# A change to a kernel

A Trainium2 kernel in raw Bass. Each change is traced through the code before it is run; then its result is given, and at the end why.

## The inputs

From the reference program:

~~~python
D_MODEL = 2048
BATCH = 1
SEQ = 256
DEPTH = 1
HEAD_DIM = 128
N_HEADS = D_MODEL // HEAD_DIM
MIX_W = N_HEADS * HEAD_DIM
A_HEADS = 3 * N_HEADS // 8
C_HEADS = N_HEADS // 4
B_HEADS = N_HEADS - A_HEADS - C_HEADS
A_W = A_HEADS * HEAD_DIM
B_W = B_HEADS * HEAD_DIM
C_W = C_HEADS * HEAD_DIM
DIL_PATTERNS = ((128, 1), (512, 4), (2048, 16))
BAND_BLK = 128
NSA_KV = 2
NSA_GROUP = B_HEADS // NSA_KV
KV_W = NSA_KV * HEAD_DIM
CMP_LEN = 32
CMP_STRIDE = 16
SLC_LEN = 64
SLC_TOPN = 8
NSA_WINDOW = 512
FORCE = 1e4
MOBA_BLK = 256
MOBA_TOPK = 3
GATHER_QBLK = 16
REL_BUCKETS = 32
REL_MAX_DIST = 1024
PEER_HEADS = 8
PEER_NKEYS = 128
PEER_EXPERTS = PEER_NKEYS * PEER_NKEYS
PEER_DQ = 256
PEER_TOPK = 16
PEER_TOKBLK = 128
PLE_DIM = 256
EPS = 1e-6
PROJ_SPLITS = (A_W, A_W, A_W, B_W, KV_W, KV_W, KV_W, KV_W, KV_W, KV_W, 3 * B_HEADS, C_W, C_W, C_W)
PROJ_COLS = sum(PROJ_SPLITS)
PROJ_BOUNDS = tuple(int(c) for c in np.cumsum(PROJ_SPLITS)[:-1])
_drawn_inputs = setup_inputs
def setup_inputs(seed: int = 0) -> dict:
    key = jax.random.key(seed)
    k = jax.random.split(key, 20)
    f32 = jnp.float32
    def nrm(kk, shape, scale):
        return jax.random.normal(kk, shape, f32) * scale
    return {
        'x': nrm(k[0], (BATCH, SEQ, D_MODEL), 1.0),
        'p': nrm(k[1], (DEPTH, BATCH, SEQ, PLE_DIM), 1.0),
        'ln_mix': 1.0 + nrm(k[2], (DEPTH, D_MODEL), 0.02),
        'w_in': nrm(k[3], (DEPTH, D_MODEL, PROJ_COLS), D_MODEL ** -0.5),
        'cmp_wk': nrm(k[4], (DEPTH, CMP_LEN, HEAD_DIM, HEAD_DIM), (CMP_LEN * HEAD_DIM) ** -0.5),
        'cmp_wv': nrm(k[5], (DEPTH, CMP_LEN, HEAD_DIM, HEAD_DIM), (CMP_LEN * HEAD_DIM) ** -0.5),
        'cmp_pos': nrm(k[6], (DEPTH, CMP_LEN, HEAD_DIM), 0.1),
        'out_norm': 1.0 + nrm(k[7], (DEPTH, MIX_W), 0.02),
        'w_out': nrm(k[8], (DEPTH, MIX_W, D_MODEL), MIX_W ** -0.5),
        'rel_bias': nrm(k[9], (REL_BUCKETS, N_HEADS), 0.5),
        'ln_ffn': 1.0 + nrm(k[10], (DEPTH, D_MODEL), 0.02),
        'peer_wq': nrm(k[11], (DEPTH, D_MODEL, PEER_HEADS * PEER_DQ), D_MODEL ** -0.5),
        'peer_keys': nrm(k[12], (DEPTH, PEER_HEADS, 2, PEER_NKEYS, PEER_DQ // 2), (PEER_DQ // 2) ** -0.5),
        'peer_u': nrm(k[13], (DEPTH, PEER_EXPERTS, D_MODEL), D_MODEL ** -0.5),
        'peer_v': nrm(k[14], (DEPTH, PEER_EXPERTS, D_MODEL), PEER_HEADS ** -0.5),
        'ln_ple': 1.0 + nrm(k[15], (DEPTH, D_MODEL), 0.02),
        'ple_gate': nrm(k[16], (DEPTH, D_MODEL, D_MODEL), D_MODEL ** -0.5),
        'ple_proj': nrm(k[17], (DEPTH, PLE_DIM, D_MODEL), PLE_DIM ** -0.5),
        'ln_final': 1.0 + nrm(k[18], (D_MODEL,), 0.02),
    }
def setup_inputs(seed=0):
    import zlib
    import numpy as np
    out = dict(_drawn_inputs(seed))
    spreads = {}
    factors = {'out_norm': 2.83, 'ln_ffn': 8.617, 'ln_ple': 64.0, 'ln_final': 8.126}
    for name, (base, spread) in spreads.items():
        noise = np.random.default_rng([zlib.crc32(name.encode()), seed]).standard_normal(out[name].shape)
        drawn = base * np.exp(spread * noise) if base else spread * noise
        out[name] = __import__('jax').numpy.asarray(drawn.astype(out[name].dtype))
    for name, factor in factors.items():
        out[name] = (out[name] * factor).astype(out[name].dtype)
    return out
~~~

## The kernel

This version passes the check below. Parts that the changes do not touch are left out, as marked.

~~~python
import math
import numpy as np
import concourse.bass as bass
from concourse import mybir
SEQ, D, HD = 256, 2048, 128
P = 128
TT = SEQ // P
KT = D // P
A_H, B_H, C_H, KV = 6, 6, 4, 2
NH = A_H + B_H + C_H
GROUP = B_H // KV
GATES = 3 * B_H
CMP_LEN, CMP_STRIDE = 32, 16
NCMP = (SEQ - CMP_LEN) // CMP_STRIDE + 1
NCMP0 = (P - CMP_LEN) // CMP_STRIDE + 1
PEER_H, NKEYS, TOPK = 8, 128, 16
# ... lines 17 to 31 left out
IN_ORDER = [KC // 2, VC // 2, *range(QB // 2, KC // 2), KS // 2, VS // 2, KW // 2, VW // 2,
            *[(u + 2 * n) // 2 for n in range(A_H // 2) for u in (QA, KA, VA)],
            QC // 2, KCC // 2, QC // 2 + 1, KCC // 2 + 1, VCC // 2, VCC // 2 + 1]
AT_GROUP = {g: n for n, g in enumerate(IN_ORDER)}
Q_UNIT = [*range(QA, QA + A_H), *range(QB, QB + B_H), *range(QC, QC + C_H)]
SQ_UNIT = [*range(KA, KA + A_H), *range(KS, KS + B_H), *range(KCC, KCC + C_H)]
CHUNK_K, CHUNK_C = 8, 256
WQ_K, WQ_RING = 4, 8
RING = 4
GRING = 8
# ... lines 42 to 49 stand in the diff
VBODY = 8
TOKB = 4
RLEN = 384
def bias_table():
# ... lines 54 to 63 left out
    count = (dist <= 128).astype(int) + (dist % 4 == 0) + (dist % 16 == 0)
    dilated = np.where((dist >= 0) & (count > 0), np.log(np.maximum(count, 1)), NEG)
# ... lines 66 to 68 left out
def calls():
    out = []
    for h in range(B_H):
        g = h // GROUP
        out.append((QB + h, KS + g, VS + g, A_H + h, A_H + h, "full", 3 * h + 1, True, False))
        out.append((QB + h, KW + g, VW + g, A_H + h, A_H + h, "full", 3 * h + 2, False, False))
        out.append((QB + h, g, g, A_H + h, A_H + h, "cmp", 3 * h, False, True))
    for h in range(A_H):
        out.append((QA + h, KA + h, VA + h, h, h, "full", None, True, True))
# ... lines 78 to 82 left out
        self.eng, self.sem, self.n, self.base = eng, sem, 0, 0
# ... lines 84 to 92 left out
        self.before, self.per_turn = self.n, per_turn
# ... lines 94 to 97 left out
def build(nc, x, p, ln_mix, w_in, cmp_wk, cmp_wv, cmp_pos, out_norm, w_out, rel_bias, ln_ffn, peer_wq,
          peer_keys, peer_u, peer_v, ln_ple, ple_gate, ple_proj, ln_final, table, out):
    fp32, f32r, i32, u32 = mybir.dt.float32, mybir.dt.float32r, mybir.dt.int32, mybir.dt.uint32
# ... lines 101 to 103 left out
    def at(name, offset, shape, dt=fp32):
        return nc.alloc_sbuf_tensor_at(name, shape, dt, offset=base + offset)
    def placer(start):
        cursor = [start]
        def place(name, shape, dt=fp32):
            o = cursor[0]
            cursor[0] += -(-int(np.prod(shape[1:])) * size[dt] // 32) * 32
            return at(name, o, shape, dt)
        return place, cursor
    KB = 1024
    hres = at("hres", 0, [P, TT, D])
# ... lines 115 to 122 left out
    pr = at("pr", 136 * KB, [P, UNITS, SEQ])
# ... lines 124 to 126 left out
    gatest = at("gatest", o_att + 3072, [GATES, SEQ])
# ... lines 128 to 130 left out
    orms = at("orms", 184 * KB, [P, 3, SEQ])
    wqraw = [at(f"wqraw{r}", (40 + 4 * r) * KB, [P, WQ_K, CHUNK_C]) for r in range(6)] + \
        [at(f"wqraw{r}", (152 + 4 * (r - 6)) * KB, [P, WQ_K, CHUNK_C]) for r in range(6, WQ_RING)]
    xf = at("xf", 136 * KB, [P, KT, SEQ])
    fsq = [at(f"fsq{b}", (168 + 2 * b) * KB, [P, TT, CHUNK_C]) for b in range(4)]
    qt = at("qt", 64 * KB, [P, 4, 2, SEQ])
    keyst = at("keyst", 190 * KB, [P, 2 * PEER_H, NKEYS])
    scores = at("scores", 168 * KB, [P, TT * PEER_H, 2, NKEYS])
# ... lines 139 to 142 left out
    ptt = at("ptt", 34 * KB, [P, PLE // P, SEQ])
    spread = at("spread", 32 * KB, [P, TT, NKEYS, P])
# ... lines 145 to 147 left out
    o_spread = [190 * KB, 160 * KB]
    tsl = [at("tsl0", 198 * KB, [P, 3, P]), at("tsl1", 201 * KB, [P, 3, P])]
    hot1 = [[at(f"hot1_{t}_{b}", o_spread[t] + 2 * b * KB, [P, TOKB, NKEYS]) for b in range(HOTS[t])]
# ... lines 151 to 162 stand in the diff
    place, cursor = placer(172 * KB)
    wg = place("wg", [P, KT, GATES])
    wghi = place("wghi", [P, KT, GATES], f32r)
# ... lines 166 to 168 left out
    assert cursor[0] <= 184 * KB
    place, cursor = placer(188 * KB)
# ... lines 171 to 176 left out
    assert cursor[0] <= 200 * KB, cursor[0]
    place, cursor = placer(184 * KB)
    s1 = place("s1", [P, 2, NKEYS])
    s2 = place("s2", [P, 2, NKEYS])
    cand = place("cand", [P, TOPK, TOPK])
    cand2 = place("cand2", [P, TOPK, TOPK])
    pick = place("pick", [P, 2, TOPK, TOPK])
    assert cursor[0] <= 190 * KB
    place, cursor = placer(200 * KB)
    ident = place("ident", [P, P])
    ones = place("ones", [P, P])
    posn = at("posn", 200 * KB + 1024, [CMP_LEN, HD])
    ongn = at("ongn", 200 * KB + 1536, [NH, HD])
    gainn = at("gainn", 200 * KB + 2048, [2 * KT, HD])
    vrow.append(at("vrow_last", cursor[0], [P, VGATH]))
# ... lines 192 to 197 stand in the diff
    ongt = place("ongt", [P, NH])
    valid = place("valid", [P, 1])
    ssq = place("ssq", [P, TT])
    rstd = place("rstd", [P, TT])
# ... lines 202 to 212 stand in the diff
    iota = place("iota", [P, NKEYS])
    expert = [place(f"expert{b}", [P, TOPK], i32) for b in range(2)]
    gsum = [place(f"gsum{b}", [P, 1]) for b in range(2)]
    gexp = [place(f"gexp{b}", [P, TOPK]) for b in range(2)]
    dots = [place(f"dots{b}", [P, TOPK]) for b in range(2)]
    gel = [place(f"gel{b}", [P, TOPK]) for b in range(2)]
# ... lines 219 to 221 left out
    vidx = [place(f"vidx{r}", [P, TT, VBODY // 2], i32) for r in range(2)]
    assert base + cursor[0] <= nc.sbuf_usable_end, (base + cursor[0], nc.sbuf_usable_end)
    SPREAD_BANK = [6, 7, 0, 1]
    banks = nc.alloc_psum_tensor("banks", [P, 8, 512], fp32)
    bank = [banks[:, b, :] for b in range(8)]
    X_BANKS = [(4, 8), (0, 4)]
    v_blocks = [slice(max((b + 1) * VCOL - VGATH, 0), (b + 2) * VCOL - VGATH) for b in range(VBLK)]
# ... lines 229 to 231 left out
    def sem(name):
        return nc.alloc_semaphore(name)
# ... lines 234 to 253 left out
    TURNS_BEFORE = {s: sum(NG[t] // 2 for t in stages[:n]) for n, s in enumerate(stages)}
# ... lines 255 to 272 left out
    hot_ready, hot1_ready = sem("tile0_one_hots"), sem("tile1_even_first_one_hots")
    hot2_ready, idx4_ready = sem("tile1_one_hots"), sem("indices_of_four_tokens")
    spread_mm, spread_sb = [[sem(f"{n}{t}") for t in range(TT)] for n in ("spread_products", "spread_copied")]
# ... lines 276 to 281 stand in the diff
    pt2_mm, pt2_sb, pp_mm, pp_sb = sem("p_transposed"), sem("p_copied"), sem("pp_mm"), sem("pp_sb")
    ple_added, out_sem = sem("ple_added"), sem("out_written")
# ... lines 284 to 289 stand in the diff
    CMP_PARTS = 4
    CALL_AT = {2 * AT_GROUP[VW // 2] + 2 + c: c for c in range(3 * B_H + A_H)}
    CALL_AT |= {2 * AT_GROUP[KCC // 2 + 1] + 1 + n: 3 * B_H + A_H + n for n in range(C_H)}
# ... lines 293 to 299 left out
    for c, call in enumerate(CALLS):
        if call[7]:
            HEAD_ORD[call[4]] = len(HEAD_ORD)
    LAST = {c: call[4] for c, call in enumerate(CALLS) if call[8]}
# ... lines 304 to 311 left out
    SPREADS = P // TOKB
    PER_STEP = SPREADS // PEER_H
    PICK_AT = 13
    V_TURNS = NKEYS // VBODY
# ... lines 316 to 318 left out
    with block:
        @block.sync
        def _(sp):
            for tt in range(TT):
                sp.dma_start(hres[:, tt, :], x[0, tt * P:(tt + 1) * P, :]).then_inc(x_in, 16)
            sp.dma_start(gain[:, :], ln_mix[0:1, :].partition_broadcast(P)).then_inc(gain_in, 16)
            def stream(stage, ngroups, after=None, between=None):
# ... lines 326 to 341 left out
                if stage == "gate":
                    sp.wait_ge(clo_ready, NKEYS)
# ... lines 344 to 349 left out
            for n in range(IN_CHUNKS):
                g, half, r = IN_ORDER[n // 2], n % 2, n % RING
# ... lines 352 to 364 left out
            def x_once_more():
                sp.wait_ge(s_pv, NC_)
                for tt in range(TT):
                    sp.dma_start(hres[:, tt, :], x[0, tt * P:(tt + 1) * P, :]).then_inc(x_in, 16)
# ... lines 369 to 389 left out
            sp.wait_ge(spread_sb[0], SPREADS)
            vview = peer_v[0].rearrange("(c q) d -> q c d", q=P)
            def v_load(c, r):
                sp.dma_start(vraw[r % VRING][:, :], vview[:, bass.ds(c, 1), VGATH:D]
                             .rearrange("q o d -> q (o d)")).then_inc(v_landed[r % VRING], 16)
            for c in range(VBODY):
                if c >= VRING:
                    sp.wait_ge(v_lo_mm, c - VRING + 1)
                v_load(c, c)
            with sp.Fori(1, V_TURNS) as i:
                for r in range(VBODY):
                    sp.wait_ge(v_lo_mm, VBODY * i + r - VRING + 1)
                    v_load(VBODY * i + r, r)
            sp.wait_ge(clo_ready, NKEYS - VRING)
            stream("gate", NG["gate"])
            sp.dma_start(gain[:, :], ln_final[None, :].partition_broadcast(P)).then_inc(gain_in, 16)
            for half in range(2):
                for tt in range(TT):
                    cols = slice(half * D // 2, (half + 1) * D // 2)
                    sp.wait_ge(fin_done[half], (tt + 1) * (half + 1))
                    sp.dma_start(out[0, tt * P:(tt + 1) * P, cols], xn[:, tt, cols]).then_inc(out_sem, 16)
            sp.wait_ge(out_sem, 16 * 2 * TT)
        @block.gpsimd
        def _(pool):
            pool.memset(ident[:, :], 0.0).then_inc(pool_step, 1)
# ... lines 415 to 437 left out
            for kv, unit in ((0, KC), (1, VC)):
                for g in range(KV):
                    a = pr[:, unit + g, :]
                    win = bass.AP(tensor=a.tensor, offset=a.offset, ap=[a.ap[0], [1, CMP_LEN], [CMP_STRIDE, NCMP]])
                    pool.tensor_tensor(xcmp[:, kv, :, g, :], win, post[:, :, None].broadcast_to([P, CMP_LEN, NCMP]),
                                       ALU.add).then_inc(xcmp_ready, 1)
# ... lines 444 to 454 left out
            def unpack(s):
                pool.wait_ge(chosen, 2 * (s + 1))
                pool.nop(nofuse=True)
                pool.tensor_copy(bidxf[:, :, :], bidx[:, :, :]).then_inc(unpacked, 1)
                pool.tensor_copy(topf[:, :, :], topi[:, :, :]).then_inc(unpacked, 1)
# ... lines 460 to 469 left out
            def name_experts(s, b):
# ... lines 471 to 481 left out
                pool.tensor_copy(expert[b][:, :], bidxf[:, 1, :]).then_inc(routed, 1)
# ... lines 483 to 488 left out
            def fetch(pairs, peeled, last=False):
                for b in range(2):
# ... lines 491 to 493 left out
                    for k in range(TOPK):
                        slot = k % GRING
                        if not (peeled and b == 0 and k < GRING):
                            pool.wait_ge(eaten, s * TOPK + k - GRING + 1)
                        pool.nop(nofuse=True)
                        dst = early_rows[slot] if peeled else rows[slot]
                        pool.indirect_dma_start(dst[:, :], None, peer_u[0],
                                                bass.IndirectOffsetOnAxis(ap=expert[b][:, k:k + 1], axis=0))\
# ... lines 502 to 515 left out
            with pool.Fori(1, PAIRS - 1) as i:
                ps.enter(i - 1, 2 * PICK_STEPS)
                fetch(i, False)
# ... lines 519 to 540 stand in the diff
                if not peeled:
                    pool.wait_ge(spread_mm[1], 4 * i + m - 3)
                if not (peeled and m == 0):
                    pool.wait_ge(hot1_ready, TOKB * n)
                pool.tensor_copy(idx4[:, :], tsl[1][:, 0, bass.ds((4 * i + m) * TOKB, TOKB)]).then_inc(idx4_ready, 1)
# ... lines 546 to 550 left out
            pool.wait_ge(tsl_sb[1], 1)
            for m in (0, 2):
                even_first_hots(0, m, True)
# ... lines 554 to 564 stand in the diff
            for g in range(NG["gate"] - 1):
                pool.wait_ge(ple_added, g + 1)
                cols = slice(g * CHUNK_C, (g + 1) * CHUNK_C)
                pool.tensor_tensor(xn[:, :, cols], hres[:, :, cols],
                                   gain[:, None, cols].broadcast_to([P, TT, CHUNK_C]), ALU.mult).then_inc(gained, 1)
        @block.scalar
        def _(act):
            def norm_sums(name):
                act.activation(xn[:, 0, :], hres[:, 0, :], ACT.Square, accum_out=ssq[:, 0:1]).then_inc(norm_sq[name], 1)
                act.wait_ge(norm_root[name], 1)
                act.activation(rstd[:, :], ssq[:, :], ACT.Sqrt).then_inc(norm_root[name], 1)
            def take_hi(name):
                for b in range(8):
                    tt, kb = b // 4, b % 4
                    act.wait_ge(tr_done[name], b + 1)
                    act.copy(xthi[:, 4 * kb:4 * kb + 4, tt * P:(tt + 1) * P],
                             bank[2 + b % 4][:, :].rearrange("p (a t) -> p a t", a=4)).then_inc(tr_hi[name], 1)
            def split_hi(stage, turn, r, peeled):
# ... lines 583 to 585 left out
                act.copy(whi[r % 2][:, :, :], raw[r][:, :, :]).then_inc(hi_ready[stage], 1)
# ... lines 587 to 615 left out
            def gate_weights_hi():
                act.wait_ge(wg_in, 16)
                act.copy(wghi[:, :, :], wg[:, :, :]).then_inc(gate_hi, 1)
# ... lines 619 to 638 left out
            def copy_pt(c):
# ... lines 640 to 643 left out
                act.copy(pts[c % 2][0:rows_, 0:w], bank[4][0:rows_, 0:w]).then_inc(s_pts, 1)
            def head_out(c):
                h = LAST[c]
                act.wait_ge(s_pv, c + 1)
                act.copy(pr[:, Q_UNIT[h], :], bank[6 + HEAD_ORD[h] % 2][:, 0:SEQ]).then_inc(s_ot, 1)
# ... lines 649 to 657 left out
            def y_high(n):
# ... lines 659 to 661 left out
                act.copy(xthi[:, a:b, :], heads(n, Q_UNIT)).then_inc(y_hi, 1)
            split_hi("in", 0, 1, True)
            gate_weights_hi()
            for j in range(IN_CHUNKS + 1):
# ... lines 666 to 672 left out
                if j == GATE_AT:
                    act.wait_ge(gate_mm, 1)
                    act.activation(gatest[:, :], bank[7][0:GATES, 0:SEQ], ACT.Sigmoid).then_inc(gate_sig, 1)
# ... lines 676 to 699 left out
            def row_squares(g):
# ... lines 701 to 703 left out
                cols = slice(g * CHUNK_C, (g + 1) * CHUNK_C)
# ... lines 705 to 725 left out
            def take_queries(g):
# ... lines 727 to 729 left out
                act.copy(qt[:, g % 4, :, :], bank[g % 2][:, :].rearrange("p (u t) -> p u t", u=2)).then_inc(evac["wq"], 1)
# ... lines 731 to 736 left out
            def route_exp(turn, b, peeled):
                s = 2 * turn + b
                act.wait_ge(chosen, 2 * (s + 1))
                act.mul(nbest[:, :], best[:, 0:1], -1.0).then_inc(nbest_ready, 1)
# ... lines 741 to 748 left out
            def copy_x(tt):
                act.copy(xps[tt][:, :], xn[:, tt, :]).then_inc(x_copied, 1)
# ... lines 751 to 754 left out
            def gelu(turn, b):
                act.wait_ge(eaten, (2 * turn + b + 1) * TOPK)
# ... lines 757 to 781 left out
            for k in range(PLE // P):
                act.wait_ge(pt2_mm, k + 1)
                act.copy(ptt[:, k, :], bank[2 + k][:, 0:SEQ]).then_inc(pt2_sb, 1)
            for n in range(8):
                act.wait_ge(pp_mm, n + 1)
                tt, cb = n // 4, n % 4
                act.copy(pp_made[:, tt, cb * 512:(cb + 1) * 512], bank[n % 2][:, :]).then_inc(pp_sb, 1)
# ... lines 789 to 792 left out
            def take_spread(tt, q, m):
                act.wait_ge(spread_mm[tt], q + 1)
                act.copy(spread[:, tt, :, bass.ds(TOKB * q, TOKB)].rearrange("p i t -> p t i"),
                         bank[SPREAD_BANK[m % HOTS[tt]]][:, :].rearrange("p (t i) -> p t i", t=TOKB)).then_inc(spread_sb[tt], 1)
            def tile0_hots(q, m, peeled):
# ... lines 798 to 800 left out
                for c in range(2):
                    for a in range(TOKB):
                        act.activation(h[c][:, a, :], iota[:, :], ACT.Abs, scale=-1.0,
                                       bias=tsl[0][:, c, bass.ds(TOKB * q + a, 1)]).then_inc(hot_dist, 1)
# ... lines 805 to 810 left out
                for a in range(TOKB):
                    act.activation(h[1][:, a, :], h[1][:, a, :], ACT.Copy,
                                   scale=tsl[0][:, 2, bass.ds(TOKB * q + a, 1)]).then_inc(hot_ready, 1)
            def peer(i, spreading, last, first=False):
                for b in range(2):
# ... lines 816 to 819 left out
                    if spreading:
                        q = (2 * (i - HALF) + b) * PER_STEP
                        for m in range(PER_STEP):
                            tile0_hots(q + m, m, first and b == 0)
# ... lines 824 to 827 left out
            with act.Fori(1, HALF) as i:
                peer(i, False, False)
            act.wait_ge(tsl_mm[0], 1)
            act.copy(tsl[0][:, :, :], bank[5][:, 0:3 * P].rearrange("p (a t) -> p a t", a=3)).then_inc(tsl_sb[0], 1)
            act.wait_ge(pp_out, 16)
            act.wait_ge(tsl_sb[0], 1)
            peer(HALF, True, False, first=True)
            with act.Fori(HALF + 1, PAIRS - 1) as i:
# ... lines 836 to 838 left out
            act.copy(tsl[1][:, :, :], bank[5][:, 0:3 * P].rearrange("p (a t) -> p a t", a=3)).then_inc(tsl_sb[1], 1)
            with act.Fori(0, SPREADS // 4) as i:
                for m in range(4):
                    take_spread(1, 4 * i + m, m)
            act.wait_ge(spread_sb[1], SPREADS)
            def v_halves(i, r, peeled=False):
                c = VBODY * i + r
                if not (peeled and r < 2):
                    act.wait_ge(v_lo_mm, c - 1)
                act.copy(chi[r % 2][:, :, :], spread[:, :, bass.ds(c, 1), :].rearrange("p a o t -> p a (o t)"))\
                    .then_inc(chi_ready, 1)
# ... lines 850 to 861 stand in the diff
            act.wait_ge(small_sb, 3)
            for n, blk in enumerate(T_BLOCKS):
                for j in range(2):
                    act.wait_ge(tr_done["ple"], 2 * n + j + 1)
                    for u in range(2):
                        k = 4 * blk + 2 * j + u
# ... lines 868 to 874 stand in the diff
            act.wait_ge(norm_root["ple"], 1)
            act.activation(rstd[:, :], ssq[:, :], ACT.Sqrt).then_inc(norm_root["ple"], 1)
            act.wait_ge(norm_done["ple"], 1)
            def group_squares(group):
                cols = bass.ds(group * CHUNK_C, CHUNK_C)
                for tt in range(TT):
                    act.activation(squares[:, tt, cols], hres[:, tt, cols], ACT.Square,
                                   accum_out=ssqs[:, tt, bass.ds(group, 1)]).then_inc(ple_sq, 1)
            def sigmoid_out(group, parity):
                act.wait_ge(mm_done["gate"], 2 * group + 2)
                first = isinstance(group, int) and group == 0
                if not first:
                    act.wait_ge(ple_added, group)
                for tt in range(TT):
                    cols = slice(tt * CHUNK_C, (tt + 1) * CHUNK_C)
                    act.activation(sig[parity][:, cols], bank[parity][:, cols], ACT.Sigmoid, scale=rstd[:, tt:tt + 1])\
                        .then_inc(evac["gate"], 1)
                if not first:
# ... lines 893 to 904 left out
        def _(dve):
# ... lines 906 to 916 left out
            def norm_piece(name, b):
                tt, cols = b // 4, slice(b % 4 * 512, (b % 4 + 1) * 512)
                dve.scalar_tensor_tensor(out=xn[:, tt, cols], in0=hres[:, tt, cols], scalar=rstd[:, tt:tt + 1],
                                         in1=gain[:, cols], op0=ALU.mult, op1=ALU.mult).then_inc(norm_done[name], 1)
            def take_lo(name, b):
                tt, kb = b // 4, b % 4
                dve.wait_ge(tr_hi[name], b + 1)
                dst = (slice(None), slice(4 * kb, 4 * kb + 4), slice(tt * P, (tt + 1) * P))
                dve.tensor_tensor(xtlo[dst], bank[2 + b % 4][:, :].rearrange("p (a t) -> p a t", a=4),
                                  xthi[dst].bitcast(fp32), ALU.subtract).then_inc(tr_lo[name], 1)
# ... lines 927 to 1057 left out
            def add_mixer(group, parity):
# ... lines 1059 to 1061 left out
                cols = bass.ds(group * CHUNK_C, CHUNK_C)
# ... lines 1063 to 1111 left out
            def split_pairs(s):
                st.wait()
                dve.tensor_scalar(bidx[:, 0, :], bestj[:, :], 4, None, ALU.logical_shift_right).then_inc(chosen, 1)
                dve.tensor_scalar(bidx[:, 1, :], bestj[:, :], TOPK - 1, None, ALU.bitwise_and).then_inc(chosen, 1)
            ROUTE_STEPS = 2 + 2 + 3 + 1 + 3 + 1
            def tile1_hots(i, m, peeled):
# ... lines 1118 to 1120 left out
                if m % 2:
                    dve.tensor_tensor(hot1[1][m][:, :, :], iota[:, None, :].broadcast_to([P, TOKB, NKEYS]),
                                      tsl[1][:, 0, bass.ds(TOKB * q, TOKB)][:, :, None]
                                      .broadcast_to([P, TOKB, NKEYS]), ALU.is_equal).then_inc(hot2_ready, 1)
                for a in range(TOKB):
                    t = TOKB * q + a
                    dve.tensor_scalar(hot2[1][m][:, a, :], iota[:, :], tsl[1][:, 1, bass.ds(t, 1)],
                                      tsl[1][:, 2, bass.ds(t, 1)], ALU.is_equal, ALU.mult).then_inc(hot2_ready, 1)
# ... lines 1129 to 1136 left out
            def peer_step(turn, b, tt, first=False, last=False, ring=rows):
                s = 2 * turn + b
                for k in range(TOPK):
                    dve.wait_ge(fetched[k % GRING], (s * (TOPK // GRING) + k // GRING + 1) * 16)
# ... lines 1141 to 1164 left out
            dve.tensor_scalar(ssq[:, :], ssq[:, :], 1.0 / D, EPS, ALU.mult, ALU.add).then_inc(norm_root["ffn"], 1)
# ... lines 1166 to 1199 left out
            with dve.Fori(1, SPREADS // 4) as i:
                for m in range(4):
                    tile1_hots(i, m, False)
            dve.wait_ge(spread_sb[1], SPREADS)
            def use_v_row(i, r, tt, peeled):
                n = TT * r + tt
                dve.wait_ge(fetched[n % VROWS], 16 * (U_FETCHES + TT * VBODY // VROWS * i + n // VROWS + 1))
                if not (peeled and r == 0):
                    dve.wait_ge(v_used, TT * VBODY * i + n - TT + 1)
                dve.scalar_tensor_tensor(out=hres[:, tt, 0:VGATH], in0=vrow[n % VROWS][:, :],
                                         scalar=slot_coef[:, bass.ds(VBODY * i + r + tt * SLOTS, 1)],
                                         in1=hres[:, tt, 0:VGATH], op0=ALU.mult, op1=ALU.add).then_inc(v_used, 1)
            def v_lows(i, r, peeled=False):
                c = VBODY * i + r
                dve.wait_ge(chi_ready, c + 1)
                if not (peeled and r < 2):
                    dve.wait_ge(v_hi_mm, c - 1)
                dve.tensor_tensor(clo[r % 2][:, :, :], spread[:, :, bass.ds(c, 1), :].rearrange("p a o t -> p a (o t)"),
# ... lines 1218 to 1224 stand in the diff
                v_lows(0, r, True)
# ... lines 1226 to 1236 stand in the diff
                    for u in range(2):
                        k = 4 * blk + 2 * j + u
                        dve.wait_ge(tr_hi["ple"], 4 * n + 2 * j + 2)
                        dve.scalar_tensor_tensor(out=xtlo[:, k, :], in0=bank[T_BANKS[n % 2][j]][:, u * SEQ:(u + 1) * SEQ],
                                                 scalar=gaint[:, 1, k:k + 1], in1=xthi[:, k, :].bitcast(fp32),
                                                 op0=ALU.mult, op1=ALU.subtract).then_inc(tr_lo["ple"], 1)
            def ple_root():
                dve.wait_ge(norm_sq["ple"], TT)
                dve.tensor_scalar(ssq[:, :], ssq[:, :], 1.0 / D, EPS, ALU.mult, ALU.add).then_inc(norm_root["ple"], 1)
                dve.wait_ge(norm_root["ple"], 2)
                dve.reciprocal(rstd[:, :], rstd[:, :]).then_inc(norm_done["ple"], 1)
            def add_ple(group, parity):
                dve.wait_ge(evac["gate"], TT * group + TT)
                cols = bass.ds(group * CHUNK_C, CHUNK_C)
                g = sig[parity][:, :].rearrange("p (t c) -> p t c", t=TT)
                st.did(dve.tensor_tensor(g, g, pp[:, :, cols], ALU.mult))
                st.wait()
                dve.tensor_tensor(hres[:, :, cols], hres[:, :, cols], g, ALU.add).then_inc(ple_added, 1)
# ... lines 1255 to 1281 left out
            dve.tensor_scalar(ssq[:, :], ssq[:, :], 1.0 / D, EPS, ALU.mult, ALU.add).then_inc(fin_root, 1)
# ... lines 1283 to 1293 left out
        def _(pe):
# ... lines 1295 to 1305 left out
            def chunk(stage, i, r, peeled):
# ... lines 1307 to 1312 left out
                for k in range(CHUNK_K):
                    kk = r % 2 * CHUNK_K + k
                    for u in range(2):
                        cols = slice(u * P, (u + 1) * P)
                        start = r % 2 == 0 and k == 0 and u == 0
                        stop = r % 2 == 1 and k == CHUNK_K - 1
                        hi, lo = whi[r % 2], wlo[r % 2]
                        dst = acc[:, u * SEQ:(u + 1) * SEQ]
                        parts = [(xthi[:, kk, cols], hi[:, k, :]), (xthi[:, kk, cols], lo[:, k, :]),
                                 (xtlo[:, kk, cols], hi[:, k, :])]
                        for n, (a, b) in enumerate(parts):
                            last = pe.matmul(dst, a, b, start=start and n == 0, stop=stop and n == 2,
                                             skip_group_check=True)
# ... lines 1326 to 1339 left out
            pe.transpose(bank[6][:, 0:CMP_LEN], posn[:, :], ident[0:CMP_LEN, 0:CMP_LEN]).then_inc(small_tr, 1)
            pe.transpose(bank[6][:, CMP_LEN:CMP_LEN + NH], ongn[:, :], ident[0:NH, 0:NH]).then_inc(small_tr, 1)
# ... lines 1342 to 1345 left out
            def in_chunk(j):
                n, half = j // 2, j % 2
                g, acc, hi, lo = IN_ORDER[n], bank[n % 2], whi[j % 2], wlo[j % 2]
# ... lines 1349 to 1351 left out
                for k in range(CHUNK_K):
                    kk = half * CHUNK_K + k
                    for u in range(2):
                        cols = slice(u * P, (u + 1) * P)
# ... lines 1356 to 1413 left out
            def score(c):
# ... lines 1415 to 1417 left out
                dst = bank[2 + c % 2]
# ... lines 1419 to 1430 left out
            def transpose_probs(c):
# ... lines 1432 to 1435 left out
                dst, pr_, dg = bank[4], pb[c % 3], diag[c % 2]
# ... lines 1437 to 1444 left out
            def values(c):
                _, _, v, _, h, kind, _, first, final = CALLS[c]
# ... lines 1447 to 1454 left out
                dst, pt = bank[6 + n % 2], pts[c % 2]
                if kind == "full":
                    pe.matmul(dst[:, 0:SEQ], pr[:, v, 0:P], pt[:, 0:SEQ], start=first, stop=False,
                              skip_group_check=True)
                    last = pe.matmul(dst[:, P:SEQ], pr[:, v, P:SEQ], pt[:, SEQ:RLEN], start=False, stop=final,
                                     skip_group_check=True)
                else:
                    pe.matmul(dst[:, 0:P], vcm[0:NCMP0, v, :], pt[0:NCMP0, 0:P], start=False, stop=False,
                              skip_group_check=True)
                    last = pe.matmul(dst[:, P:SEQ], vcm[0:NCMP, v, :], pt[0:NCMP, P:SEQ], start=False, stop=final,
                                     skip_group_check=True)
# ... lines 1466 to 1569 left out
            def transpose_slots(tt):
                pe.wait_ge(coef_ready, (tt + 1) * PEER_H)
                cols = slice(tt * SLOTS, (tt + 1) * SLOTS)
                for a, src in enumerate((slot_idx[:, 0, cols], slot_idx[:, 1, cols], slot_coef[:, cols])):
                    last = pe.transpose(bank[5][:, a * P:(a + 1) * P], src, ident[:, :])
                last.then_inc(tsl_mm[tt], 1)
            def spread_group(tt, i, m, peeled):
# ... lines 1577 to 1584 left out
                if not peeled:
                    pe.wait_ge(spread_sb[tt], q + 1 - HOTS[tt])
# ... lines 1587 to 1590 left out
            for tt in range(TT):
                transpose_slots(tt)
                for m in range(HOTS[tt]):
                    spread_group(tt, 0, m, True)
# ... lines 1595 to 1601 stand in the diff
                    if x is clo[r % 2]:
# ... lines 1603 to 1617 stand in the diff
            for r in range(VBODY):
                v_products(0, r, first=r == 0)
            with pe.Fori(1, V_TURNS - 1) as i:
                for r in range(VBODY):
                    v_products(i, r)
            for r in range(VBODY - 1):
                v_products(V_TURNS - 1, r)
            pe.wait_ge(vhi_ready, NKEYS)
# ... lines 1626 to 1643 stand in the diff
                    for u in range(2):
                        k = 4 * blk + 2 * j + u
                        for tt in range(TT):
# ... lines 1647 to 1653 stand in the diff
         "peer_wq", "peer_keys", "peer_u", "peer_v", "ln_ple", "ple_gate", "ple_proj", "ln_final"]
def kernel(**inputs):
    import concourse.bacc as bacc
# ... lines 1657 to 1659 left out
    for name in NAMES:
        a = np.ascontiguousarray(inputs[name])
        arrays[f"{name}_dram"] = a
        args.append(nc.dram_tensor(f"{name}_dram", a.shape, mybir.dt.from_np(a.dtype), kind="ExternalInput").ap())
    arrays["table_dram"] = bias_table()
    args.append(nc.dram_tensor("table_dram", arrays["table_dram"].shape, mybir.dt.float32, kind="ExternalInput").ap())
    args.append(nc.dram_tensor("out_dram", (1, SEQ, D), mybir.dt.float32, kind="ExternalOutput").ap())
# ... lines 1667 to 1669 left out
~~~

## The check

Each version is built for the chip and then run in the instruction-level simulator with its race detector on. The run must end, and the outputs must be finite and agree with the reference within bounds. A version can fail by a data race, a semaphore race, a deadlock, NaN or inf, wrong values, a read of memory that it has not written, or a refusal by the build. The simulator fills memory that was never written with NaN and refuses most reads of bytes that still belong to an earlier tile.

## Change 1, to the kernel above

~~~diff
--- before.py
+++ after.py
@@ -42,8 +42,10 @@
 SLOTS = PEER_H * TOPK
 VBLK = 3
 VCOL = 512
-VGATH = 576
+VGATH = 704
+VPLAIN = 128
 VDENSE = D - VGATH
+VSPLIT = VDENSE - VPLAIN
 PIECE = 64
 VRING = 4
 VROWS = 8
@@ -151,12 +153,16 @@
             for t in range(TT)]
     hot2 = [[at(f"hot2_{t}_{b}", o_spread[t] + 2 * (HOTS[t] + b) * KB, [P, TOKB, NKEYS]) for b in range(HOTS[t])]
             for t in range(TT)]
-    vraw = [at(f"vraw{r}", (176 + 6 * r) * KB, [P, VDENSE]) for r in range(VRING)]
-    vlo = [at(f"vlo{r}", (176 + 6 * r) * KB, [P, VDENSE], f32r) for r in range(VRING)]
-    vhi = [at(f"vhi{b}", (160 + 6 * b) * KB, [P, VDENSE], f32r) for b in range(2)]
-    chi = [at(f"chi{b}", (172 + b) * KB, [P, TT, P], f32r) for b in range(2)]
-    clo = [at(f"clo{b}", (174 + b) * KB, [P, TT, P], f32r) for b in range(2)]
-    vrow = [at(f"vrow{r}", 16 * KB + 4 * VGATH * r, [P, VGATH]) for r in range(VROWS - 1)]
+    vraw = [at(f"vraw{r}", (176 * KB + 256) + 4 * VDENSE * r, [P, VDENSE]) for r in range(VRING)]
+    vlo = [at(f"vlo{r}", (176 * KB + 256) + 4 * VDENSE * r + 4 * VPLAIN, [P, VSPLIT], f32r) for r in range(VRING)]
+    vhi = [at(f"vhi{b}", 160 * KB + 4 * VSPLIT * b, [P, VSPLIT], f32r) for b in range(2)]
+    chi = [at(f"chi{b}", (172 + b) * KB + 256, [P, TT, P], f32r) for b in range(2)]
+    clo = [at(f"clo{b}", (174 + b) * KB + 256, [P, TT, P], f32r) for b in range(2)]
+    vrow = [at(f"vrow{r}", 16 * KB + 4 * VGATH * r, [P, VGATH]) for r in range(5)]
+    vrow.append(at("vrow5", 160 * KB + 8 * VSPLIT, [P, VGATH]))
+    vrow.append(at("vrow6", 176 * KB + 256 + 4 * VRING * VDENSE, [P, VGATH]))
+    vplain = at("vplain", 16 * KB, [P, TT * P])
+    assert 8 * VSPLIT + 4 * VGATH + 16 * P * TT <= 16 * KB + 256 and 4 * VRING * VDENSE + 4 * VGATH <= 24 * KB - 256
     pp = at("pp", 136 * KB, [P, TT, D])
     squares = at("squares", 160 * KB, [P, TT, D])
     sig = [at(f"sig{b}", (152 + 2 * b) * KB, [P, TT * CHUNK_C]) for b in range(2)]
@@ -192,6 +198,11 @@
     slot_idx = place("slot_idx", [P, 2, TT * SLOTS])
     top = place("top", [P, 2, TOPK])
     topi = place("topi", [P, 2, TOPK], u32)
+    topf = place("topf", [P, 2, TOPK])
+    best = place("best", [P, TOPK])
+    bestj = place("bestj", [P, TOPK], u32)
+    bidx = place("bidx", [P, 2, TOPK], u32)
+    bidxf = place("bidxf", [P, 2, TOPK])
     slot_row = place("slot_row", [P, TT * SLOTS], i32)
     slot_coef = place("slot_coef", [P, TT * SLOTS])
     post = place("post", [P, CMP_LEN])
@@ -202,11 +213,6 @@
     negmax = [place(f"negmax{b}", [P, TT]) for b in range(2)]
     zsum = [place(f"zsum{b}", [P, TT]) for b in range(2)]
     rz = [place(f"rz{b}", [P, TT]) for b in range(2)]
-    topf = place("topf", [P, 2, TOPK])
-    best = place("best", [P, TOPK])
-    bestj = place("bestj", [P, TOPK], u32)
-    bidx = place("bidx", [P, 2, TOPK], u32)
-    bidxf = place("bidxf", [P, 2, TOPK])
     picked = place("picked", [P, 2, TOPK])
     row4 = place("row4", [P, TOPK])
     nbest = place("nbest", [P, 1])
@@ -276,6 +282,7 @@
     v_landed = [sem(f"v_landed{r}") for r in range(VRING)]
     chi_ready, clo_ready, vhi_ready, vlo_ready = sem("chi_ready"), sem("clo_ready"), sem("vhi_ready"), sem("vlo_ready")
     v_hi_mm, v_lo_mm = sem("v_hi_products"), sem("v_lo_products")
+    vplain_mm, vplain_sb, vplain_tr = sem("plain_columns_done"), sem("plain_columns_copied"), sem("plain_columns_transposed")
     vidx_ready, v_used = sem("vidx_ready"), sem("v_rows_used")
     U_FETCHES = PEER_H * TT * TOPK // GRING
     coef_ready, pp_out, pp_in, p_in = sem("coef_ready"), sem("pp_out"), sem("pp_in"), sem("p_in")
@@ -284,6 +291,7 @@
     fin_root, v_final, sums_added = sem("final_root"), sem("v_last_products"), sem("v_sums_added")
     ple_sq, gained, fin_done = sem("ple_squares"), sem("gain_applied"), [sem(f"final_half{h}") for h in range(2)]
     T_BLOCKS = (0, 1, 2, 3)
+    FIRST_OVER_HOTS = (5, 6, 7)
     T_BANKS = [(6, 7), (2, 5)]
     CALLS = calls()
     NC_ = len(CALLS)
@@ -519,22 +527,27 @@
             ps.leave(PAIRS - 2)
             fetch(PAIRS - 1, False, last=True)
             pieces = peer_v[0].rearrange("e (f c) -> (e f) c", c=PIECE)
-            def v_fetch(i, half, first=False):
+            by_tile = slot_row[:, :].rearrange("p (t s) -> p t s", t=TT)
+            def v_index(i, half):
+                pool.tensor_copy(vidx[half][:, :, :], by_tile[:, :, bass.ds(VBODY * i + half * VBODY // 2, VBODY // 2)])\
+                    .then_inc(vidx_ready, 1)
+            def v_fetch(i, half, first=False, last=False):
                 idx, count = vidx[half], VBODY // 2
                 c0 = VBODY * i + half * count
-                by_tile = slot_row[:, :].rearrange("p (t s) -> p t s", t=TT)
-                pool.tensor_copy(idx[:, :, :], by_tile[:, :, bass.ds(c0, count)]).then_inc(vidx_ready, 1)
                 pool.wait_ge(vidx_ready, 2 * i + half + 1)
                 pool.nop(nofuse=True)
                 for j in range(TT * count):
-                    if first and vrow[j] is vrow[-1]:
+                    if first and j in FIRST_OVER_HOTS:
                         pool.wait_ge(hot2_ready, (2 * TOKB + 1) * SPREADS // 2)
-                    if not first:
-                        pool.wait_ge(v_used, TT * c0 + j - VROWS + 1)
+                        pool.wait_ge(spread_sb[1], SPREADS)
+                    if not first and j % TT == 0:
+                        pool.wait_ge(v_used, TT * c0 + j + TT - VROWS)
                         pool.nop(nofuse=True)
                     pool.indirect_dma_start(vrow[j][:, :], None, pieces,
                                             bass.IndirectOffsetOnAxis(ap=idx[:, j % TT, j // TT:j // TT + 1], axis=0))\
                         .then_inc(fetched[j], 16)
+                    if j == VROWS - TT and not (last and half == 1):
+                        v_index(i + half, 1 - half)
             pool.wait_ge(eaten, PEER_STEPS * TOPK)
             def even_first_hots(i, m, peeled):
                 n = 2 * i + m // 2
@@ -554,11 +567,14 @@
             with pool.Fori(1, SPREADS // 4) as i:
                 for m in (0, 2):
                     even_first_hots(i, m, False)
+            v_index(0, 0)
             v_fetch(0, 0, first=True)
             v_fetch(0, 1)
-            with pool.Fori(1, V_TURNS) as i:
+            with pool.Fori(1, V_TURNS - 1) as i:
                 v_fetch(i, 0)
                 v_fetch(i, 1)
+            v_fetch(V_TURNS - 1, 0, last=True)
+            v_fetch(V_TURNS - 1, 1, last=True)
             pool.wait_ge(clo_ready, NKEYS)
             split_first_lo("gate")
             pool.wait_ge(gain_in, 48)
@@ -850,12 +866,15 @@
                 act.wait_ge(v_landed[r % VRING], 16 * (VBODY // VRING * i + r // VRING + 1))
                 if not (peeled and r < 2):
                     act.wait_ge(v_hi_mm, c - 1)
-                act.copy(vhi[r % 2][:, :], vraw[r % VRING][:, :]).then_inc(vhi_ready, 1)
+                act.copy(vhi[r % 2][:, :], vraw[r % VRING][:, VPLAIN:]).then_inc(vhi_ready, 1)
             for r in range(VBODY):
                 v_halves(0, r, True)
             with act.Fori(1, V_TURNS) as i:
                 for r in range(VBODY):
                     v_halves(i, r)
+            act.wait_ge(v_used, TT * (NKEYS - VROWS // TT) + 1)
+            act.wait_ge(vplain_mm, 1)
+            act.copy(vplain[:, :], bank[VBLK - 1][:, SEQ:2 * SEQ]).then_inc(vplain_sb, 1)
             act.wait_ge(clo_ready, NKEYS)
             for r in range(2):
                 split_hi("gate", 0, r, True)
@@ -868,7 +887,7 @@
                         act.activation(xthi[:, k, :], bank[T_BANKS[n % 2][j]][:, u * SEQ:(u + 1) * SEQ], ACT.Copy,
                                        scale=gaint[:, 1, k:k + 1]).then_inc(tr_hi["ple"], 1)
             act.wait_ge(v_used, TT * SLOTS)
-            act.wait_ge(sums_added, TT * VBLK)
+            act.wait_ge(sums_added, TT * (VBLK + 1))
             for tt in range(TT):
                 act.activation(squares[:, tt, :], hres[:, tt, :], ACT.Square, accum_out=ssq[:, tt:tt + 1])\
                     .then_inc(norm_sq["ple"], 1)
@@ -1218,7 +1237,7 @@
                                   chi[r % 2][:, :, :].bitcast(fp32), ALU.subtract).then_inc(clo_ready, 1)
                 use_v_row(i, r, 0, peeled)
                 dve.wait_ge(vhi_ready, c + 1)
-                dve.tensor_tensor(vlo[r % VRING][:, :], vraw[r % VRING][:, :], vhi[r % 2][:, :].bitcast(fp32),
+                dve.tensor_tensor(vlo[r % VRING][:, :], vraw[r % VRING][:, VPLAIN:], vhi[r % 2][:, :].bitcast(fp32),
                                   ALU.subtract).then_inc(vlo_ready, 1)
                 use_v_row(i, r, 1, peeled)
             for r in range(VBODY):
@@ -1226,11 +1245,18 @@
             with dve.Fori(1, V_TURNS) as i:
                 for r in range(VBODY):
                     v_lows(i, r)
-            for n, b in enumerate(range(VBLK)):
+            for b in range(VBLK):
+                lo = max(v_blocks[b].start, VPLAIN)
                 for tt in range(TT):
-                    dve.wait_ge(v_final, TT * n + tt + 1)
-                    cols = hres[:, tt, VGATH + v_blocks[b].start:VGATH + v_blocks[b].stop]
-                    dve.tensor_tensor(cols, cols, bank[tt * VBLK + VBLK - 1 - b][:, 0:v_blocks[b].stop - v_blocks[b].start], ALU.add).then_inc(sums_added, 1)
+                    dve.wait_ge(v_final, TT * b + tt + 1)
+                    cols = hres[:, tt, VGATH + lo:VGATH + v_blocks[b].stop]
+                    dve.tensor_tensor(cols, cols, bank[tt * VBLK + VBLK - 1 - b][:, lo - v_blocks[b].start:v_blocks[b].stop - v_blocks[b].start],
+                                      ALU.add).then_inc(sums_added, 1)
+                if b == 0:
+                    dve.wait_ge(vplain_tr, 1)
+                    for tt in range(TT):
+                        cols = hres[:, tt, VGATH:VGATH + VPLAIN]
+                        dve.tensor_tensor(cols, cols, bank[6][:, tt * P:(tt + 1) * P], ALU.add).then_inc(sums_added, 1)
             dve.wait_ge(small_sb, 3)
             for n, blk in enumerate(T_BLOCKS):
                 for j in range(2):
@@ -1595,7 +1621,16 @@
                 with pe.Fori(1, SPREADS // HOTS[tt]) as i:
                     for m in range(HOTS[tt]):
                         spread_group(tt, i, m, False)
-            def v_products(i, r, first=False, final=False):
+            def v_block(tt, b):
+                cols = v_blocks[b]
+                lo = max(cols.start, VPLAIN)
+                bk = bank[tt * VBLK + VBLK - 1 - b]
+                return bk[:, lo - cols.start:cols.stop - cols.start], slice(lo - VPLAIN, cols.stop - VPLAIN)
+            def v_plain(i, r, first=False, stop=False):
+                return pe.matmul(bank[VBLK - 1][:, SEQ:2 * SEQ], vraw[r % VRING][:, 0:VPLAIN],
+                                 spread[:, :, bass.ds(VBODY * i + r, 1), :].rearrange("p a o t -> p a (o t)"),
+                                 start=False, stop=stop, skip_group_check=True)
+            def v_products(i, r, first=False):
                 c = VBODY * i + r
                 pe.wait_ge(vhi_ready, c + 1)
                 for x in (chi[r % 2], clo[r % 2]):
@@ -1603,15 +1638,16 @@
                         pe.wait_ge(clo_ready, c + 1)
                     for tt in range(TT):
                         for b in range(VBLK):
-                            last = pe.matmul(bank[tt * VBLK + VBLK - 1 - b][:, 0:v_blocks[b].stop - v_blocks[b].start], x[:, tt, :],
-                                             vhi[r % 2][:, v_blocks[b]],
-                                             start=first and x is chi[0], stop=False, skip_group_check=True)
+                            dst, cols = v_block(tt, b)
+                            last = pe.matmul(dst, x[:, tt, :], vhi[r % 2][:, cols], start=first and x is chi[0],
+                                             stop=False, skip_group_check=True)
                 last.then_inc(v_hi_mm, 1)
+                v_plain(i, r)
                 pe.wait_ge(vlo_ready, c + 1)
                 for tt in range(TT):
                     for b in range(VBLK):
-                        last = pe.matmul(bank[tt * VBLK + VBLK - 1 - b][:, 0:v_blocks[b].stop - v_blocks[b].start], chi[r % 2][:, tt, :],
-                                         vlo[r % VRING][:, v_blocks[b]], start=False, stop=final,
+                        dst, cols = v_block(tt, b)
+                        last = pe.matmul(dst, chi[r % 2][:, tt, :], vlo[r % VRING][:, cols], start=False, stop=False,
                                          skip_group_check=True)
                 last.then_inc(v_lo_mm, 1)
             pe.wait_ge(spread_sb[1], SPREADS)
@@ -1626,18 +1662,23 @@
             pe.wait_ge(clo_ready, NKEYS)
             pe.wait_ge(vlo_ready, NKEYS)
             r = VBODY - 1
+            v_plain(V_TURNS - 1, r, stop=True).then_inc(vplain_mm, 1)
             for b in range(VBLK):
-                cols = v_blocks[b]
                 for tt in range(TT):
+                    dst, cols = v_block(tt, b)
                     for n, (x, v) in enumerate(((chi, vhi[r % 2]), (clo, vhi[r % 2]), (chi, vlo[r % VRING]))):
-                        last = pe.matmul(bank[tt * VBLK + VBLK - 1 - b][:, 0:cols.stop - cols.start], x[r % 2][:, tt, :], v[:, cols], start=False,
-                                         stop=n == 2, skip_group_check=True)
+                        last = pe.matmul(dst, x[r % 2][:, tt, :], v[:, cols], start=False, stop=n == 2,
+                                         skip_group_check=True)
                     last.then_inc(v_final, 1)
+                if b == 0:
+                    pe.wait_ge(vplain_sb, 1)
+                    for tt in range(TT):
+                        last = pe.transpose(bank[6][:, tt * P:(tt + 1) * P], vplain[:, tt * P:(tt + 1) * P], ident[:, :])
+                    last.then_inc(vplain_tr, 1)
             for n, blk in enumerate(T_BLOCKS):
                 if n == 0:
                     pe.wait_ge(v_used, TT * SLOTS)
-                else:
-                    pe.wait_ge(sums_added, TT * n)
+                pe.wait_ge(sums_added, TT * (max(n, 1) + 1))
                 if n >= 2:
                     pe.wait_ge(tr_lo["ple"], 4 * (n - 1))
                 for j in range(2):
@@ -1647,7 +1688,7 @@
                             last = pe.transpose(bank[T_BANKS[n % 2][j]][:, u * SEQ + tt * P:u * SEQ + (tt + 1) * P],
                                                 hres[:, tt, k * P:(k + 1) * P], ident[:, :])
                     last.then_inc(tr_done["ple"], 1)
-            pe.wait_ge(sums_added, TT * VBLK)
+            pe.wait_ge(sums_added, TT * (VBLK + 1))
             pe.wait_ge(tr_lo["ple"], KT // 2)
             run("gate")
 NAMES = ["x", "p", "ln_mix", "w_in", "cmp_wk", "cmp_wv", "cmp_pos", "out_norm", "w_out", "rel_bias", "ln_ffn",
~~~

### Trace

1. Hunks in order, no judgement.
 - Constants: `VGATH` 576→704, `VPLAIN = 128`, `VDENSE` = 1344, `VSPLIT` = 1216.
 - Placement: `vraw`, `vlo`, `vhi`, `chi`, `clo`, `vrow` move; `vplain` is new at 16 KB.
 - Small tiles: `topf`, `best`, `bestj`, `bidx`, `bidxf` move up, under `vrow_last`.
 - Semaphores `vplain_mm`, `vplain_sb`, `vplain_tr`; the tuple `FIRST_OVER_HOTS`.
 - Pool: `v_index` is separate; `v_fetch` waits once per pair; the last turn is peeled.
 - ACT: `vhi` takes columns from `VPLAIN`; a copy of `bank[VBLK - 1][:, SEQ:2 * SEQ]` goes to `vplain`; the `sums_added` wait becomes 8.
 - DVE: `vlo` is narrowed; the block sums are clipped at `VPLAIN`; two sums from bank 6 are added.
 - PE: `v_block`, `v_plain`, two transposes to bank 6, new `sums_added` waits.

2. Placement in bytes. `vhi` holds 2·4864 = 9728 from 163840, ending at 173568. `vrow5` adds 2816, ending at 176384, which is 172 KB + 256, where `chi` starts. `chi` and `clo` end at 176 KB + 256, where `vraw0` starts. Four `vraw` of 5376 end at 201984, and `vrow6` ends at 204800 = 200 KB. Both assertions hold with equality (16640 and 24320). `vrow0..4` end at 30464, below `spread` at 32 KB. `vlo` starts 512 bytes into its `vraw`, so the 128 plain columns survive the in-place subtraction. The placement closes.

3. `vrow_last` at 201 KB is now 2816 bytes. Above it lie `slot_idx` 2048, `top` 128, `topi` 128, then the moved 128 + 64 + 64 + 128 + 128 = 512. The total is 2816, so `slot_row` stays outside. Slots 5, 6 and 7 wait on `hot2_ready` and `spread_sb[1], SPREADS` first, by which time the routing, the slot transposes and the tile-1 products have finished. Closed.

4. Pool fetches. For half 1 of turn 0, `c0` = 4: at j = 0 the wait is v_used ≥ 8 + 0 + 2 − 8 = 2, covering the earlier rows in slots 0 and 1; at j = 6 it is 8. Then `v_index(1, 0)` rewrites `vidx[0]`, whose eight rows have all been used and so have landed. Middle turn i = 7, half 0: `c0` = 56, and j = 6 waits for 112, all prior rows. `vidx_ready` needs 2i + half + 1, and each `v_index` precedes its fetch. The last turn's half 1 makes no further index. Total increments are 32. Closed, with no cycle.

5. `vplain` overlaps `vrow0`. Slot 0 is last used by n = 248, giving v_used 249. The ACT wait is 2·(128 − 4) + 1 = 249. Closed.

6. Operands of `v_plain`: `vraw[:, 0:128]` stationary and `spread` over 2·128 tokens moving, both fp32 in SBUF, with a 256-column output. `vraw` has landed because PE waited on `vhi_ready`, which ACT raised after `v_landed`. The slot is reloaded only after `v_lo_mm`, raised by a later PE product. The operands are sound.

7. Which columns does `v_plain` write, and are they free? It writes bank 2, columns 256 to 511. `v_blocks[0]` is slice(0, 2·512 − 704) = (0, 320). For b = 0, `lo` = 128, so `bk[:, lo - cols.start:cols.stop - cols.start]` is columns 128 to 319, and tt = 0 gives bank 0·3 + 2 − 0 = 2. The ranges share columns 256 to 319, which is 64 columns.

8. Numeric effect over the trips. At r = 0 the `chi[0]` product on bank 2 has `start=True`, clearing the bits of the whole bank, and it sets them on columns 128 to 319. The first `v_plain` has `start=False`: by the Trainium skill's PSUM page it adds where the bit is set (256 to 319) and overwrites where it is clear (320 to 511). From there both streams add into the 64 shared columns on every trip to c = 127. The plain sums for tokens 0 to 63 and tile 0's output columns 960 to 1023 each receive the other's sum. The values are finite and wrong.

9. Does anything order the ACT read of bank 2 against PE? PE issues `v_plain(V_TURNS - 1, r, stop=True).then_inc(vplain_mm, 1)` and goes straight to b = 0, tt = 0, whose three products write bank 2 columns 128 to 319. Its next wait is `pe.wait_ge(vplain_sb, 1)`, after both tt of b = 0. ACT does `act.wait_ge(vplain_mm, 1)` and reads bank 2 columns 256 to 511. The increment at `vplain_mm` permits the read while the three products are still to run. ACT's earlier wait on `v_used` concerns DVE's rows and holds PE back in no way. PE writes and ACT reads columns 256 to 319 unordered. Even with disjoint columns, the skill's PSUM page makes simultaneous access by two engines to one bank and quadrant a collision.

10. DVE makes it worse: after `v_final` ≥ 1 it reads bank 2 columns 128 to 319, with nothing against ACT's read of the same bank. This is a second unordered bank pair.

11. Remaining waits. `sums_added` goes 2 (b = 0), 4 (plain), 6, 8. PE waits 4, 4, 6, 8 for blocks 0 to 3. Block 0 rewrites bank 6 after the plain sums have read it; block 1 uses banks 2 and 5 after b = 0 was read. Output columns up to 1023 are complete at 4, since 704 + 320 = 1024. ACT's 8 matches. The chain `vplain_mm` → `vplain_sb` → `vplain_tr` → DVE has no back edge, so no deadlock closes.

12. Weighing. Two faults share one root: bank 2 holds both the plain columns and tile 0's first block. The wrong sums are certain on every schedule, but they are seen only when the outputs are compared. The unordered PE write and ACT read of bank 2 are present in the code on every schedule and meet the race detector during the run. The forecast is a data race on bank 2, at the copy into `vplain`, with wrong values as the failure that would remain behind it.

Verdict before the run: it fails with a data race (chance of passing: 4 in 100).

### Result

The version failed with a data race.

~~~text
PsumBankConflict: PSUM bank conflict (core 0): Activation READ(banks) and the earlier PE WRITE(banks) both use PSUM bank 2, partitions 0-31, and nothing orders them: the earlier instruction is PE instruction #6467 and engine Activation is only synchronized with PE instructions through #6464.
Prior Instruction I-11322 :  PE Matmult out=[dt.float32@banks_set+1152:[[4096, 128], [1, 192]]] in=[dt.float32r@vlo3_131_set:[[1216, 128], [1, 192]], dt.float32r@chi1_135_set:[[256, 128], [1, 128]]] start_tensor_calc=False stop_tensor_calc=True tile_size=(128, 128) tile_position=(0, 0)  update:S[v_last_products]++1
Current Instruction I-4010 : ACT TensorCopy wait:S[plain_columns_done]>=1 out=[dt.float32@vplain_145_set:[[256, 128], [1, 256]]] in=[dt.float32@banks_set+1280:[[4096, 128], [1, 256]]]  update:S[plain_columns_copied]++1
~~~

## Trying a fix

Step 9 of the trace found this. PE #6467 is the third b = 0, tt = 0 product, writing 192 columns of bank 2; ACT's I-4010 follows `plain_columns_done`, raised at #6464. Moving the plain sums to bank 7 also mends steps 7, 8 and 10; their first product then needs `start`.

~~~diff
--- before.py
+++ after.py
@@ -350,4 +350,5 @@
                 if stage == "gate":
                     sp.wait_ge(clo_ready, NKEYS)
+                    sp.wait_ge(vplain_mm, 1)
                     sp.wait_ge(pp_out, 16)
                     sp.dma_start(pp[:, :, :], ppdram).then_inc(pp_in, 16)
@@ -875,5 +876,5 @@
             act.wait_ge(v_used, TT * (NKEYS - VROWS // TT) + 1)
             act.wait_ge(vplain_mm, 1)
-            act.copy(vplain[:, :], bank[VBLK - 1][:, SEQ:2 * SEQ]).then_inc(vplain_sb, 1)
+            act.copy(vplain[:, :], bank[7][:, SEQ:2 * SEQ]).then_inc(vplain_sb, 1)
             act.wait_ge(clo_ready, NKEYS)
             for r in range(2):
@@ -1628,7 +1629,7 @@
                 return bk[:, lo - cols.start:cols.stop - cols.start], slice(lo - VPLAIN, cols.stop - VPLAIN)
             def v_plain(i, r, first=False, stop=False):
-                return pe.matmul(bank[VBLK - 1][:, SEQ:2 * SEQ], vraw[r % VRING][:, 0:VPLAIN],
+                return pe.matmul(bank[7][:, SEQ:2 * SEQ], vraw[r % VRING][:, 0:VPLAIN],
                                  spread[:, :, bass.ds(VBODY * i + r, 1), :].rearrange("p a o t -> p a (o t)"),
-                                 start=False, stop=stop, skip_group_check=True)
+                                 start=first, stop=stop, skip_group_check=True)
             def v_products(i, r, first=False):
                 c = VBODY * i + r
@@ -1643,5 +1644,5 @@
                                              stop=False, skip_group_check=True)
                 last.then_inc(v_hi_mm, 1)
-                v_plain(i, r)
+                v_plain(i, r, first)
                 pe.wait_ge(vlo_ready, c + 1)
                 for tt in range(TT):
~~~

The blocks fill banks 0 to 5. Bank 7 is free after `spread_sb[1]` reaches `SPREADS`, and PE rewrites it only after `vplain_sb`. `start=first` clears the bits once. `v_plain` also reads `spread` after `clo_ready`, so the gate stream now waits for `vplain_mm`, which depends on no gate load. The left-out gate placement remains the risk, as another engine may overwrite `spread` early; a pass is likelier than not. Chance of passing: 77 in 100.

The patched version passed the check.

The pass confirms that bank 7 holds the plain sums without conflict; the patched version was not run on a chip. The move cures the race and the shared sums, and gives up none of the change. The extra `vplain_mm` wait stands after left-out lines of `stream`: it holds the `pp` load and what `sp` issues after it, but no load that those lines may issue before it. The `pp` load covers only keys 80 to 111 of tile 1 in `spread`, which PE has read by the time `clo_ready` reaches `NKEYS`. Whether a later load needs the wait rests on gate placement in left-out lines.

## Why change 1 failed

The rule is from the Trainium skill's PSUM page: two engines may not use one bank and quadrant at once, even at disjoint columns. Before the change each block had a bank of its own, and DVE read it only after `v_final`, raised by the last PE product there.

A chip would be harmed: that page reports an error and wrong data for such collisions, and the shared columns give wrong sums without one. Neither was run on a chip.

The trace in hindsight. Step 9 decided it, by setting ACT's release against the products that PE still had to issue on the same bank.

Step 7's overlap of 64 columns is borne out by the printed offsets, 1152 to 1343 against 1280 to 1535. The wrong sums of step 8 and the DVE and ACT pair of step 10 follow from the code, but the message reports neither: the run stopped before any outputs were compared. The patched version has neither, since the plain sums left bank 2.

Step 6 checks when the `vraw` slot is reloaded but not how long `spread` must last. The new product reads `spread` on PE, and `clo_ready` at `NKEYS` covers those reads only through key 125, since ACT's wait before the last `chi` copy, which DVE waits for, is for `v_lo_mm` at 126; whether a gate load reaches the bytes of the last two keys rests on left-out lines.

Step 3's remark that the routing has finished rests in part on left-out lines too. The patched version keeps the layout, fetch waits and `vplain` overlap of steps 2 to 5, so its pass supports them in the simulator.

To carry over. When a new accumulation is put into a PSUM bank already in use, intersect its columns with every other product's range in that bank and quadrant, and check that every access to that bank and quadrant by another engine is ordered before or after the read, not only the new product.
